# A change to a kernel

A Trainium2 kernel in raw Bass. Each change is traced through the code before it is run; then its result is given, and at the end why.

## The inputs

From the reference program:

~~~python
D_MODEL = 1024
BATCH = 1
SEQ = 512
DEPTH = 2
CHUNK = 64
N_META = 16
Q_BLOCK = 128
ROPE_THETA = 500000.0
NORM_EPS = 1e-6
POOL_WINDOWS = (2, 4, 8, 16)
POOL_GROUP = D_MODEL // 8
POOL_WIDTH = POOL_GROUP * len(POOL_WINDOWS)
DA_HEADS = 4
DA_DIM = 64
DA_VDIM = 2 * DA_DIM
DA_QK = DA_HEADS * 2 * DA_DIM
DA_WIDTH = DA_HEADS * DA_VDIM
DA_ROPE = DA_DIM // 4
DA_SUBLN_EPS = 1e-5
RW_HEAD = 64
RW_WIDTH = D_MODEL // 2
RW_HEADS = RW_WIDTH // RW_HEAD
RW_DECAY_LORA = 64
RW_A_LORA = 64
RW_GATE_LORA = 128
RW_SHIFT_WIDTH = 3 * RW_WIDTH + RW_DECAY_LORA + RW_A_LORA + RW_GATE_LORA
RW_SPLITS = (RW_WIDTH, 2 * RW_WIDTH, 3 * RW_WIDTH, 3 * RW_WIDTH + RW_DECAY_LORA,
             3 * RW_WIDTH + RW_DECAY_LORA + RW_A_LORA)
RW_GN_EPS = 64e-5
N_BRANCH = 3
BRANCH_WIDTH = 512
IN_PARTS = (POOL_WIDTH, DA_QK, DA_QK, DA_WIDTH, RW_SHIFT_WIDTH, N_BRANCH * D_MODEL)
IN_WIDTH = sum(IN_PARTS)
IN_SPLITS = tuple(int(s) for s in np.cumsum(IN_PARTS)[:-1])
D_FF = 2816
def setup_inputs(seed=0):
    out = dict(first_inputs(seed))
    for name, value in second_inputs(seed + 1).items():
        if name != "x":
            out[name + "_2"] = value
    return out
def setup_inputs(seed=0):
    import zlib
    import numpy as np
    out = dict(_drawn_inputs(seed))
    spreads = {}
    factors = {}
    for name, (base, spread) in spreads.items():
        noise = np.random.default_rng([zlib.crc32(name.encode()), seed]).standard_normal(out[name].shape)
        drawn = base * np.exp(spread * noise) if base else spread * noise
        out[name] = jnp.asarray(drawn.astype(out[name].dtype))
    for name, factor in factors.items():
        out[name] = (out[name] * factor).astype(out[name].dtype)
    return out
~~~

## The kernel

This version passes the check below. Parts that the changes do not touch are left out, as marked.

~~~python
import math
import numpy as np
import concourse.bass as bass
from concourse import mybir
from contextlib import ExitStack
F32 = mybir.dt.float32
F32R = mybir.dt.float32r
I32 = mybir.dt.int32
ALU = mybir.AluOpType
ACT = mybir.ActivationFunctionType
AX = mybir.AxisListType
MUL, ADD, SUB, MAX, MIN = ALU.mult, ALU.add, ALU.subtract, ALU.max, ALU.min
T = 528
# ... lines 14 to 22 left out
    at, n = {}, 0
    def add(name, w):
        nonlocal n
        at[name] = n
# ... lines 27 to 39 left out
    at, n = {}, 0
# ... lines 41 to 43 left out
        at[name] = (n, w)
# ... lines 45 to 47 left out
        at[name] = (m, w)
# ... lines 49 to 51 left out
def consts(block):
    at, n = const_plan()
# ... lines 54 to 100 left out
    return c[:, o:o + 1088 + NB].copy()
class Signal:
    def __init__(self, sem, step=1):
        self.sem, self.step, self.n, self.at, self.known = sem, step, 0, {}, False
    def done(self, key):
        self.n += self.step
        assert self.at.setdefault(key, self.n) == self.n, key
        return self.sem, self.step
# ... lines 109 to 113 left out
    def wait_ge(self, sem, value):
        if self.seen.get(sem.name, 0) < value:
            self.seen[sem.name] = value
            self.e.wait_ge(sem, value)
class Counting:
# ... lines 119 to 122 left out
    tensor_tensor_scan = preload_act_table_set = memset = reciprocal = activation = copy = sem_inc = op
# ... lines 124 to 130 left out
class Banks:
    def __init__(self, signals):
        self.s, self.at = signals, {}
        self.restart()
    def restart(self):
        self.by, self.next, self.lim = [None] * 8, 0, 8
# ... lines 137 to 144 left out
    def await_empty(self, w, b, n=1):
        for x in range(b, b + n):
            if self.by[x]:
                name, key = self.by[x]
                w.wait_ge(*self.s[name][key])
    def emptied_by(self, b, n, name, key):
        for x in range(b, b + n):
            self.by[x] = (name, key)
class Slabs:
    def __init__(self):
        self.rows, self.index, self.n = [], {}, 0
# ... lines 156 to 170 left out
        return sum(p[3] * p[5] for p in self.rows[i][0])
NRING = 5
NHIGH = 4
SLAB = 1024
AHEAD = 3
# ... lines 176 to 182 stand in the diff
        o, w = self.cat[name]
        return self.K[:, o:o + w]
    def col(self, name, i=0, l=None):
        o = self.cols_at[name if l is None else (name, l)] + i
        return self.COLS[:, o:o + 1]
# ... lines 188 to 194 left out
    def views(self, i):
        pieces, split, _, _, hs = self.slabs.rows[i]
        out, o = [], 0
        for p in pieces:
            n = p[3] * p[5]
            cut = [x[:, o:o + n].rearrange("p (k c) -> p k c", k=p[3])
                   for x in ((self.highR[:, hs], self.ringR[:, i % NRING]) if split else (self.ring[:, i % NRING],))]
# ... lines 202 to 207 left out
def high_parts(k, e, w, upto):
    while k.hi_at < min(upto, len(k.slabs.rows)):
        i = k.hi_at
        k.hi_at += 1
        if k.slabs.rows[i][1]:
# ... lines 213 to 218 left out
            e.copy(k.highR[:, hs, 0:n], k.ring[:, i % NRING, 0:n]).then_inc(*k.s["hi"].done(i))
def low_parts(k, e, w, name, upto):
    while k.lo_at[name] < min(upto, len(k.slabs.rows)):
        i = k.lo_at[name]
        k.lo_at[name] += 1
        if k.slabs.rows[i][1] and k.slabs.rows[i][2] == name:
            n, hs = k.slabs.size(i), k.slabs.rows[i][4]
            w.wait_ge(*k.s["hi"][i])
            e.tensor_tensor(k.ringR[:, i % NRING, 0:n], k.ring[:, i % NRING, 0:n],
                            k.highR[:, hs, 0:n].bitcast(F32), SUB).then_inc(*k.s[name].done(i))
def mm(e, out, lhsT, rhs, start, stop):
    return e.matmul(out, lhsT, rhs, start=start, stop=stop, skip_group_check=True)
def mm3(e, out, w, x, start, stop):
    mm(e, out, w[0], x[0], start, False)
    mm(e, out, w[0], x[1], False, False)
    return mm(e, out, w[1], x[0], False, stop)
def project(k, e, w, m0, rhs, b, n=T, first=True, last=True):
    nk, ins = w[0].shape[1], None
    for hi, (a, ln) in enumerate(HALVES[n]):
        for q in range(nk):
            ins = mm3(e, k.PS[:, b + hi, 0:ln], tuple(v[:, q, m0:m0 + 128] for v in w), rhs(q, a, ln),
                      first and q == 0, last and q == nk - 1)
    return ins
def project_two(k, e, w, slabs, rhs, made, at, n=T, cut=False):
    ins = [None, None]
    def product(i, q, hi):
# ... lines 245 to 247 left out
        ins[i] = mm3(e, k.PS[:, at[i] + hi, 0:ln], tuple(v[:, q, :] for v in k.views(slabs[i])[0]), rhs(q, a, ln),
                     q == 0, q == 7)
    for q in range(8):
        if cut and q == 0:
            w.wait_ge(*made("first"))
            for i in range(2):
                product(i, 0, 1)
        w.wait_ge(*made(q))
        for i in range(2):
            for hi in range(len(HALVES[n])):
                if not (cut and q == 0 and hi == 1):
                    product(i, q, hi)
    return ins
def colsum(k, e, mat, src, b, n=T, first=True, last=True):
    ins = None
    for hi, (a, ln) in enumerate(HALVES[n]):
        ins = mm(e, k.PS[:, b + hi, 0:ln], mat, src[:, a:a + ln], first, last)
    return ins
def rms_pe(k, e, w, st, dst, n, summed=True):
    s = k.s
    k.banks.await_empty(w, 0, 2)
    for q in (0, 7) if summed else range(8):
        w.wait_ge(*(s["rms_dve"][st, "sum", 6] if summed and q == 0 else s["rms_act"][st, "square", q]))
        for hi, (a, ln) in reversed(tuple(enumerate(HALVES[n]))):
            ins = mm(e, k.PS[:, hi, 0:ln], k.c("one"), dst(q)[:, a:a + ln], q == 0, q == 7)
# ... lines 273 to 301 left out
def pieces(q):
    return (("first", slice(264, T)), (0, slice(0, 264))) if q == 0 else ((q, slice(0, T)),)
def normed_act(k, e, w, st, dst, key):
    for q in range(8):
        for name, cols in pieces(q):
            w.wait_ge(*k.s["rms_dve"][st, "scaled", name])
            e.copy(dst(q)[:, cols], k.H[:, q, cols]).then_inc(*k.s["part_act"].done(key + (name,)))
def normed_dve(k, e, w, q, high, key):
    for name, cols in pieces(q):
        w.wait_ge(*k.s["part_act"][key + (name,)])
        e.tensor_tensor(k.HR[:, q, cols], k.H[:, q, cols], high(q)[:, cols].bitcast(F32), SUB).then_inc(
            *k.s["part_dve"].done(key + (name,)))
def rms_dve(k, e, w, st, src, dst, rs, gname, l, low=None):
    s = k.s
    for q in range(8):
        if low and q:
            low(q - 1)
        for name, cols in pieces(q) if low else ((q, slice(0, 512)),):
# ... lines 320 to 322 left out
    if low:
        low(7)
# ... lines 325 to 337 left out
def gate_pe(k, e, w, l, i):
# ... lines 339 to 345 left out
    for hi, (a, ln) in enumerate(HALVES[T - FIRST[l]]):
        k.banks.await_empty(w, 6 + hi)
        for q in range(8):
            ins = mm3(e, k.PS[:, 6 + hi, 0:ln], tuple(v[:, q, :] for v in wv), k.hx(q, FIRST[l] + a, ln), q == 0, q == 7)
# ... lines 350 to 356 left out
def pool_in_pe(k, e, w, l, g):
# ... lines 358 to 361 left out
    for hi, (a, ln) in enumerate(HALVES[T]):
        k.banks.await_empty(w, 6 + hi)
        for q in range(8):
            ins = mm3(e, k.PS[:, 6 + hi, 0:ln], tuple(v[:, q, :] for v in wv), k.hx(q, a, ln), q == 0, q == 7)
# ... lines 366 to 371 left out
def pool_out_pe(k, e, w, l, g):
# ... lines 373 to 377 left out
    for hi, (a, ln) in enumerate(HALVES[T]):
        k.banks.await_empty(w, 6 + hi)
        mm(e, k.PS[:, 6 + hi, 0:ln], pw[:, 0, :], k.pooled(g)[:, 16 + a:16 + a + ln], True, True).then_inc(
# ... lines 381 to 394 left out
def fill_act(k, e, w, l, at):
    s, f = k.s, k.fill[l]
    slabs, events = f.log[at]
    while k.fill_at["act"] < events:
# ... lines 399 to 415 left out
        elif what == "pool_in":
            w.wait_ge(*s["pool_pe"][l, i, "in", hi])
            w.wait_ge(*s["pool_dve"][l, "zero"])
            e.copy(k.UU[i][:, 16 + a:16 + a + ln], k.PS[:, 6 + hi, 0:ln]).then_inc(*s["pool_act"].done((l, i, "in", hi)))
# ... lines 420 to 425 left out
def fill_dve(k, e, w, l, at):
    s, f = k.s, k.fill[l]
    low_parts(k, e, w, "lo_dve", f.log[at][0] + AHEAD - 1)
    while k.fill_at["dve"] < f.log[at][1]:
# ... lines 430 to 446 left out
        e.scalar_tensor_tensor(out=dst[:, 16:544], in0=src[:, 16:544], scalar=1.0 / (2 << g), in1=u[:, 16:544],
                               op0=MUL, op1=SUB).then_inc(*s["pool_dve"].done((l, g, "body")))
        w.wait_ge(*s["pool_dve"][l, g, "body"])
        e.tensor_tensor(dst[:, 16:32], head, u[:, 16:32], SUB).then_inc(*s["pool_dve"].done((l, g, "pooled")))
# ... lines 451 to 453 left out
    s, banks = k.s, k.banks
    P, A, V = s["lin_pe"], s["lin_act"], s["lin_dve"]
# ... lines 456 to 495 left out
def inputs_act(k, e, w, l):
    s, at = k.s, k.banks.at
    P, A, V = s["lin_pe"], s["lin_act"], s["lin_dve"]
    for i in range(14):
# ... lines 500 to 524 left out
        e.copy(k.tv(k.raw[i % 2][:, 1:529]), k.pv(at[l, "in", i])).then_inc(*A.done((l, "raw", i)))
# ... lines 526 to 536 left out
def inputs_dve(k, e, w, l):
    s, at = k.s, k.banks.at
    P, A, V = s["lin_pe"], s["lin_act"], s["lin_dve"]
    for i in range(2):
        e.memset(k.raw[i][:, 0:1], 0.0).then_inc(*V.done((l, "zero", i)))
# ... lines 542 to 583 left out
    for i, m in enumerate(STEPS):
# ... lines 585 to 601 left out
        w.wait_ge(*A[l, "raw", i])
        e.tensor_tensor(k.dif[i % 2], r[:, 0:T], r[:, 1:529], SUB).then_inc(*V.done((l, "dif", i)))
# ... lines 604 to 633 left out
def core_pe(k, e, w, l, fill):
    s, banks = k.s, k.banks
    P, V, A = s["core_pe"], s["core_dve"], s["core_act"]
# ... lines 637 to 639 left out
    for j, (t0, n) in enumerate(TILES):
# ... lines 641 to 643 left out
        for kind, (src, by) in enumerate(((k.Vf, "core_act"), (k.BH, "core_act"), (k.Kf, "core_act"),
                                          (k.AH, "core_dve"))):
# ... lines 646 to 655 left out
        def product(name, left, right, by):
# ... lines 657 to 684 left out
        w.wait_ge(*A[key(("turned", 0))])
# ... lines 686 to 704 left out
        w.wait_ge(*V[key(("turned", 3))])
# ... lines 706 to 722 left out
        w.wait_ge(*A[key(("turned", 1))])
        w.wait_ge(*A[key(("turned", 2))])
# ... lines 725 to 768 left out
def core_act(k, e, w, l, fill):
    s, at = k.s, k.banks.at
    P, V, A = s["core_pe"], s["core_dve"], s["core_act"]
    U = k.U
    fill()
    for j, (t0, n) in enumerate(TILES):
# ... lines 775 to 778 left out
        for kind, dst in enumerate((k.VT, k.BT, k.KT)):
            w.wait_ge(*P[key(("turn", kind))])
            e.copy(dst[0:n], k.PS[0:n, at[key(("turn", kind))], :].rearrange("p (q x) -> p q x", q=4)).then_inc(
                *A.done(key(("turned", kind))))
        w.wait_ge(*P[key("D")])
        e.copy(k.bD[0:n, :, 0:cw], heads("D")).then_inc(*A.done(key("D")))
# ... lines 785 to 787 left out
        e.copy(k.bAT[0:n, :, 0:cw], heads("AT4")).then_inc(*A.done(key("AT4")))
        w.wait_ge(*P[key("C2")])
        e.copy(k.bC[0:n, :, 0:cw], heads("C2")).then_inc(*A.done(key("C2")))
        w.wait_ge(*P[key("NV")])
        e.copy(U[0][0:n, :, 64:128], k.PS[0:n, at[key("NV")], :].rearrange("p (h d) -> p h d", h=8)).then_inc(
# ... lines 793 to 797 left out
        e.copy(U[2 if j else 1][0:n], k.PS[0:n, b:b + 2, :].rearrange("p g (q x) -> p (g q) x", q=4)).then_inc(
# ... lines 799 to 807 left out
    s, at = k.s, k.banks.at
    P, V, A = s["core_pe"], s["core_dve"], s["core_act"]
# ... lines 810 to 929 left out
    s, at = k.s, k.banks.at
# ... lines 931 to 958 left out
def attention_pe(k, e, w, l, fill):
    s, banks = k.s, k.banks
    P, V, A = s["att_pe"], s["att_dve"], s["att_act"]
    def rotate(m):
        b = banks.place(w, (l, "rot", m), 2)
        w.wait_ge(*A[l, "raw", m])
# ... lines 965 to 975 left out
    for half in range(2):
# ... lines 977 to 992 left out
    mm(e, k.PS[:, 5, 0:2], k.c("one"), k.lp, True, True).then_inc(*P.done((l, "lambda")))
# ... lines 994 to 1008 left out
    def turned(u):
        j, h = UNITS[u]
        n = TILES[j][1]
        banks.await_empty(w, 4, 2)
        w.wait_ge(*V[l, "ab", u])
        for kt in range(j + 1):
            k0, kn = TILES[kt]
            out = k.PS[0:kn, 5, 0:n] if kt == 0 else k.PS[0:kn, 4, (kt - 1) * 128:(kt - 1) * 128 + n]
            ins = e.transpose(out, k.AB[u % 2][0:n, k0:k0 + kn], k.c("id")[0:n, 0:n])
        ins.then_inc(*P.done((l, "turned", u)))
# ... lines 1019 to 1046 left out
def attention_act(k, e, w, l, fill):
    s, at = k.s, k.banks.at
    P, V, A = s["att_pe"], s["att_dve"], s["att_act"]
    w.wait_ge(*s["post_dve"][l, "out", 3])
    for m in range(8):
# ... lines 1052 to 1055 left out
        e.copy(k.tv(k.raw_qk[m % 2]), k.pv(at[l, "qk", m])).then_inc(*A.done((l, "raw", m)))
    for half in range(2):
        for kh in range(2):
            high_parts(k, e, w, k.slabs.index["v", l, half, kh] + AHEAD)
        for j in (1, 3):
            n = TILES[j][1]
            w.wait_ge(*P[l, "v", half, 1, j])
            e.copy(k.VTa[0:n, j, half * 256:half * 256 + 256], k.PS[0:n, j, 0:256]).then_inc(
# ... lines 1064 to 1066 left out
    def turned(u):
        j, h = UNITS[u]
        n = TILES[j][1]
        w.wait_ge(*P[l, "turned", u])
        ins = e.copy(k.AT[u % 2][0:16, 0, 0:n], k.PS[0:16, 5, 0:n])
        if j:
            ins = e.copy(k.AT[u % 2][:, 1:j + 1, 0:n], k.PS[:, 4, 0:128 * j].rearrange("p (a t) -> p a t", a=j))
        ins.then_inc(*A.done((l, "at", u)))
# ... lines 1075 to 1093 left out
    for u in range(len(UNITS) + 1):
# ... lines 1095 to 1099 left out
        if u:
# ... lines 1101 to 1104 left out
            e.copy(k.BD[:, h, t0:t0 + n], k.PS[:, 4, 0:n]).then_inc(*A.done((l, "bd", u - 1)))
# ... lines 1106 to 1113 left out
    for q in range(4):
        e.copy(k.branch(2, q)[0], k.Rf[:, q]).then_inc(*s["part_act"].done((l, 2, q)))
        fill()
    w.wait_ge(*V[l, "out", 3])
    for it in range(3):
        regate(k, e, w, l, it)
    for q in range(4):
        e.copy(k.branch(1, q)[0], k.BD[:, q]).then_inc(*s["part_act"].done((l, 1, q)))
        fill()
def attention_dve(k, e, w, l, fill):
    s, at = k.s, k.banks.at
    P, V, A, G = s["att_pe"], s["att_dve"], s["att_act"], s["att_pool"]
# ... lines 1126 to 1129 left out
    def rotated(m):
        raw, rt = k.raw_qk[m % 2], k.rot_qk[m % 2]
# ... lines 1132 to 1151 left out
    for half in range(2):
# ... lines 1153 to 1160 left out
    e.tensor_tensor(k.lam, k.le[:, 0:1], k.le[:, 1:2], SUB).then_inc(*V.done((l, "lam0")))
    w.wait_ge(*V[l, "lam0"])
    e.tensor_scalar(k.lam, k.lam, linit, None, ADD).then_inc(*V.done((l, "lam")))
    def soft(u):
# ... lines 1165 to 1192 left out
        if u >= 2:
            w.wait_ge(*P[l, "turned", u - 2])
        w.wait_ge(*V[l, "second", u])
        e.scalar_tensor_tensor(out=k.AB[i][0:n, 0:nk], in0=k.EE[i][0:n, 0:nk], scalar=sc[0:n, 10:11],
                               in1=k.EE[i][0:n, T:T + nk], op0=MUL, op1=SUB).then_inc(*step("ab"))
# ... lines 1198 to 1212 left out
    for n, src in ((2, k.Rf), (1, k.BD)):
        for q in range(4):
            high, low = k.branch(n, q)
            w.wait_ge(*s["part_act"][l, n, q])
            e.tensor_tensor(low, src[:, q], high.bitcast(F32), SUB).then_inc(*s["part_dve"].done((l, n, q)))
            fill()
def attention_pool(k, e, w, l, fill):
# ... lines 1220 to 1222 left out
    for m in range(8):
        raw = k.raw_qk[m % 2]
        w.wait_ge(*s["att_act"][l, "raw", m])
        if m >= 4:
            w.wait_ge(*s["att_pe"][l, "rot", m])
        e.tensor_tensor(k.Qf[:, m] if m < 4 else raw, raw, k.c("cos"), MUL).then_inc(*s["att_pool"].done((l, "cos", m)))
# ... lines 1229 to 1245 left out
def layer_dve(k, e, w, l):
    low = lambda q: normed_dve(k, e, w, q, lambda q: k.XR[:, q], (l, "h"))
# ... lines 1248 to 1250 left out
    s, banks = k.s, k.banks
# ... lines 1252 to 1265 left out
    at = [banks.place(w, ("out", l, m), 2) for m in range(2)]
# ... lines 1267 to 1283 left out
def merge_act(k, e, w, l):
# ... lines 1285 to 1287 left out
    for q in range(4):
        w.wait_ge(*s["pool_act"][l, q, "out", 1])
        e.copy(k.branch(0, q)[0], k.UU[q][:, 16:544]).then_inc(*s["part_act"].done((l, 0, q)))
# ... lines 1291 to 1302 left out
def merge_dve(k, e, w, l):
    s, at = k.s, k.banks.at
    own, n_own = slice(FIRST[l], T), T - FIRST[l]
    low_parts(k, e, w, "lo_dve", k.slabs.index["branch", l, 0, BRANCHES[0]] + AHEAD)
    for q in range(4):
        high, low = k.branch(0, q)
        w.wait_ge(*s["part_act"][l, 0, q])
        e.tensor_tensor(low, k.UU[q][:, 16:544], high.bitcast(F32), SUB).then_inc(*s["part_dve"].done((l, 0, q)))
    for m in range(8):
# ... lines 1312 to 1325 left out
        e.scalar_tensor_tensor(out=k.MR[:, m, own], in0=k.MG[:, m, own], scalar=0.5, in1=k.MH[:, m, own].bitcast(F32),
                               op0=MUL, op1=SUB).then_inc(*s["part_dve"].done((l, "merged", m)))
# ... lines 1328 to 1349 left out
    s, banks = k.s, k.banks
# ... lines 1351 to 1357 left out
    s, at = k.s, k.banks.at
# ... lines 1359 to 1386 left out
    s, banks = k.s, k.banks
# ... lines 1388 to 1425 left out
def ffn_act(k, e, w, l):
    s, at = k.s, k.banks.at
    A = s["ffn_act"]
# ... lines 1429 to 1439 left out
    def part(f):
# ... lines 1441 to 1443 left out
        e.copy(k.gated(f)[0][:, own], k.HF[:, f, own]).then_inc(*s["part_act"].done((l, "hf", f)))
    for f in range(NFF):
        for p in range(2):
# ... lines 1447 to 1452 left out
            e.copy(k.tv(k.RW[f % 2][p][:, 2 + FIRST[l]:530], T - FIRST[l]), k.pv(at["up", l, f, p], T - FIRST[l])).then_inc(*A.done((l, "raw", f, p)))
# ... lines 1454 to 1471 left out
def ffn_dve(k, e, w, l):
    s, at = k.s, k.banks.at
    V = s["ffn_dve"]
# ... lines 1475 to 1480 left out
    low = lambda q: normed_dve(k, e, w, q, lambda q: k.HH[:, q], (l, "f"))
# ... lines 1482 to 1484 left out
    def part(f):
        w.wait_ge(*s["part_act"][l, "hf", f])
        high, low = k.gated(f)
        e.tensor_tensor(low[:, own], k.HF[:, f, own], high[:, own].bitcast(F32), SUB).then_inc(*s["part_dve"].done((l, "hf", f)))
    for f in range(NFF):
# ... lines 1490 to 1492 left out
        for p in range(2):
# ... lines 1494 to 1496 left out
            w.wait_ge(*s["ffn_act"][l, "raw", f, p])
# ... lines 1498 to 1541 left out
    s, banks = k.s, k.banks
# ... lines 1543 to 1545 left out
        ins = colsum(k, e, k.c("one"), src(q), b, 512, q == 0, q == nt - 1)
# ... lines 1547 to 1571 left out
def ln_dve(k, e, w, st, src, dst, rs, nt, width, after=None):
    s, at = k.s, k.banks.at
    V = s["ln_dve"]
# ... lines 1575 to 1588 left out
    A = k.s["ln_act"]
# ... lines 1590 to 1599 left out
    V = k.s["ln_dve"]
# ... lines 1601 to 1607 left out
    V = k.s["ln_dve"]
# ... lines 1609 to 1622 left out
def mixer_pe(k, e, w):
    s, banks = k.s, k.banks
# ... lines 1625 to 1643 left out
    P, V, A = s["hgrn_pe"], s["hgrn_dve"], s["hgrn_act"]
# ... lines 1645 to 1713 left out
    banks.next = 4
    for h in range(4):
        b = banks.place(w, ("norm", h), 1, 4)
        w.wait_ge(*A["square", h])
        mm(e, k.PS[:, b, 0:512], k.c("one"), k.SQ[:, h], True, True).then_inc(*P.done(("norm", h)))
# ... lines 1719 to 1723 left out
def out2_pe(k, e, w):
    s, banks = k.s, k.banks
# ... lines 1726 to 1738 left out
    def product(b, x, i, wv):
# ... lines 1740 to 1767 left out
def mixer_act(k, e, w):
    s, at = k.s, k.banks.at
    A, V, P = s["hgrn_act"], s["hgrn_dve"], s["hgrn_pe"]
    def high_u(q):
        w.wait_ge(*s["ln_act"]["mod1", q])
        e.copy(k.UHm[:, q], k.UU2[:, q]).then_inc(*s["part_act"].done(("u", q)))
# ... lines 1774 to 1790 left out
        elif kind in (0, 3):
# ... lines 1792 to 1811 left out
    for c in range(4):
        w.wait_ge(*P["VT", c])
        e.copy(k.VTm[:, c, :], k.PS[:, c, :]).then_inc(*A.done(("VT", c)))
# ... lines 1815 to 1820 left out
    for lev in range(4):
        if lev:
            w.wait_ge(*P["KT", lev - 1])
            e.copy(k.KT2[:, lev - 1, :], k.PS[:, 4 + 2 * (lev % 2), :]).then_inc(*A.done(("KT", lev - 1)))
# ... lines 1825 to 1833 left out
    def high(q):
# ... lines 1835 to 1838 left out
        e.copy(k.GHm[:, q], (k.OO if q < 4 else k.QF)[:, q % 4]).then_inc(*s["part_act"].done(("mixed", q)))
# ... lines 1840 to 1867 left out
def turned_act(k, e, w, i):
    s = k.s
    b = 2 * (i % 2)
    for part in range(2):
        w.wait_ge(*s["route_pe"]["turned", i])
        if i >= 2:
            w.wait_ge(*s["route_pe"]["router", i - 2])
        e.copy(k.uT[i % 2][:, 4 * part:4 * part + 4], k.PS[:, b + part, :].rearrange("p (q t) -> p q t", q=4)).then_inc(
            *s["route_act"].done(("turned", i, part)))
def mixer_dve(k, e, w):
    s, at = k.s, k.banks.at
    A, V, P, C = s["hgrn_act"], s["hgrn_dve"], s["hgrn_pe"], s["conv_dve"]
    def low_u(q):
        w.wait_ge(*s["part_act"]["u", q])
        e.tensor_tensor(k.URm[:, q], k.UU2[:, q], k.UHm[:, q].bitcast(F32), SUB).then_inc(
# ... lines 1883 to 1885 left out
    e.tensor_tensor(LB[:, 0], lb0, lb0, SUB).then_inc(*V.done(("lb", 0)))
# ... lines 1887 to 1891 left out
    e.tensor_tensor(LB[:, 3], LB[:, 2], LB[:, 2], SUB).then_inc(*V.done(("lb", 3)))
# ... lines 1893 to 1924 left out
    def spans(lev):
# ... lines 1926 to 1935 left out
        e.tensor_tensor(to_queries, upper, ref, SUB).then_inc(*V.done(("level", lev, "d")))
# ... lines 1937 to 1965 left out
        elif kind in (1, 3):
# ... lines 1967 to 2027 left out
    def low(q):
        w.wait_ge(*s["part_act"]["mixed", q])
        e.tensor_tensor(k.lowm[q // 4][:, q % 4], (k.OO if q < 4 else k.QF)[:, q % 4], k.GHm[:, q].bitcast(F32),
                        SUB).then_inc(*s["part_dve"].done(("mixed", q)))
# ... lines 2032 to 2082 left out
def mixer_pool(k, e, w):
# ... lines 2084 to 2087 left out
        part = {"g1": 16, "sh2": 24, "sc2": 32, "g2": 40}
# ... lines 2089 to 2100 left out
    for i in range(4):
        w.wait_ge(*s["ln_dve"]["mod2", "out", i])
        e.dma_start(k.ug[128 * i:128 * i + 128, :], k.u[i]).then_inc(*s["u_out"].done(i))
    w.wait_ge(*s["u_out"][3])
# ... lines 2105 to 2125 left out
def routing_pe(k, e, w):
    s, banks = k.s, k.banks
    rw = k.colr("router_w_2", 0, 128).rearrange("p (k e) -> p k e", k=8)
    banks.await_empty(w, 4)
    for i in range(4):
# ... lines 2131 to 2136 left out
        ins.then_inc(*s["route_pe"].done(("turned", i)))
        banks.emptied_by(b, 1, "route_act", ("turned", i, 0))
        banks.emptied_by(b + 1, 1, "route_act", ("turned", i, 1))
        for q in range(8):
            w.wait_ge(*s["route_act"]["turned", i, q // 4])
            ins = mm(e, k.PS[:, 4, 16 * i:16 * i + 16], k.uT[i % 2][:, q], rw[:, q, :], q == 0, q == 7)
# ... lines 2143 to 2145 left out
    w.wait_ge(*s["route_dve"]["select"])
    w.wait_ge(*s["load"]["cst2"])
    sel = q3(k.R[5])
    mm(e, k.PS[:, 5, 0:64], k.c("tri"), q1(k.R[5]), True, False)
    for i in range(4):
        ins = mm(e, k.PS[:, 5, 16 * i + 16:80].rearrange("p (t e) -> p t e", e=16), k.c("one"),
                 sel[:, i].unsqueeze(1).broadcast_to([128, 4 - i, 16]), False, i == 3)
    ins.then_inc(*s["route_pe"].done("slots"))
    banks.emptied_by(5, 1, "route_dve", "slots")
    def table():
        banks.await_empty(w, 6)
        for c in range(8):
            w.wait_ge(*s["route_dve"]["place", c // 4])
            ins = mm(e, k.PS[:, 6, 0:2 * NB], k.place[:, c], k.what[:, c], c == 0, c == 7)
        ins.then_inc(*s["route_pe"].done("table"))
        banks.emptied_by(6, 1, "route_dve", "weights")
    first_rows_pe(k, e, w, table)
def first_rows_pe(k, e, w, table):
    w.wait_ge(*k.s["route_dve"]["first slots"])
    for part in range(2):
        b = k.banks.place(w, ("block rows", 0, part))
        for q in range(4):
# ... lines 2168 to 2170 left out
            for i in range(4):
                ins = mm(e, k.PS[:, b, 128 * q:128 * q + 128], k.u[i][:, c:c + 128], k.hot[:, i], i == 0, i == 3)
        ins.then_inc(*k.s["moe_pe"].done((0, "rows", part)))
        k.banks.emptied_by(b, 1, "moe_dve", (0, "rows", part))
# ... lines 2175 to 2179 left out
def routing_dve(k, e, w):
# ... lines 2181 to 2190 left out
    D = s["route_dve"]
# ... lines 2192 to 2238 left out
    blocks, ci, first = k.r16[3:6]
# ... lines 2240 to 2243 left out
    e.tensor_reduce(blocks, k.over4, AX.X, ADD).then_inc(*t)
    t = step.after()
    e.tensor_tensor_scan(ci, k.c("one")[:, 0:16], blocks, 0.0, MUL, ADD).then_inc(*t)
    t = step.after()
    e.tensor_tensor(first, ci, blocks, SUB).then_inc(*t)
# ... lines 2249 to 2262 left out
    e.tensor_copy(k.eb[:, 0:1], k.eb0).then_inc(*D.done("first expert"))
# ... lines 2264 to 2276 left out
    e.tensor_tensor(k.within, k.past[:, :, 0:NB], k.past[:, :, 1:NB + 1], SUB).then_inc(*step.on())
# ... lines 2278 to 2282 left out
    for n in range(2):
        c = slice(4 * n, 4 * n + 4)
        e.tensor_tensor(k.place[:, c], k.nth[:, c].unsqueeze(2).broadcast_to([128, 4, 128]),
                        places.unsqueeze(1).broadcast_to([128, 4, 128]), ALU.is_equal).then_inc(*D.done(("place", n)))
    expert_low(k, e, w, 0)
# ... lines 2288 to 2290 left out
    expert_low(k, e, w, 1)
    w.wait_ge(*s["load"]["cst2"])
    step = Chain(w, D, "blocks")
# ... lines 2294 to 2301 left out
    e.tensor_copy(k.eb[:, 1:NB], k.ebf[:, 1:NB]).then_inc(*D.done("experts"))
    expert_low(k, e, w, 2)
    turn_dve(k, e, w, 0)
    e.tensor_copy(k.nblk, ci[:, 15:16]).then_inc(*D.done("count"))
    e.tensor_copy(k.idx, k.SL).then_inc(*D.done("index"))
NRAW = 16
# ... lines 2308 to 2314 stand in the diff
            raw, _, high = expert_slab(k, g)
# ... lines 2316 to 2332 stand in the diff
        w.wait_ge(*k.s["rows"][bk])
        for q in range(4):
            c = 512 * part + 128 * q
            ins = e.transpose(k.PS[:, b, q * 128:q * 128 + 128], k.GG[:, c:c + 128], k.c("id"))
        ins.then_inc(*k.s["moe_pe"].done((bk, "rows", part)))
        k.banks.emptied_by(b, 1, "moe_dve", (bk, "rows", part))
# ... lines 2339 to 2341 left out
def turn_act(k, e, w, bk):
    for part in range(2):
        src, (high, low) = rows_of(k, bk, part)
        if bk >= 2:
            w.wait_ge(*k.s["moe_pe"]["slab", 12 * (bk - 2) + 7])
        w.wait_ge(*k.s["moe_pe"][bk, "rows", part])
        e.copy(high, src).then_inc(*k.s["moe_act"].done((bk, "rows", part)))
def turn_dve(k, e, w, bk):
    for part in range(2):
        src, (high, low) = rows_of(k, bk, part)
        w.wait_ge(*k.s["moe_act"][bk, "rows", part])
        e.tensor_tensor(low, src, high.bitcast(F32), SUB).then_inc(*k.s["moe_dve"].done((bk, "rows", part)))
def block_pe(k, e, w, bk):
    s, banks = k.s, k.banks
    P, V = s["moe_pe"], s["moe_dve"]
    x = k.UB[bk % 2]
    g = 12 * bk
    def slab(i):
        w.wait_ge(*V["low", g + i])
        raw, low, high = expert_slab(k, g + i)
        return [v.rearrange("p (k n) -> p k n", k=2) for v in (high, low)]
    b = banks.place(w, ("gate", bk))
    for i in range(4):
# ... lines 2365 to 2367 left out
        for q in (2 * i, 2 * i + 1):
            ins = mm3(e, k.PS[:, b, :], (x[0][:, q, :], x[1][:, q, :]), (ws[0][:, q % 2], ws[1][:, q % 2]), q == 0, q == 7)
        ins.then_inc(*P.done(("slab", g + i)))
    banks.emptied_by(b, 1, "moe_act", (bk, "silu"))
    if bk + 1 < NB:
        turn_pe(k, e, w, bk + 1)
    def up(half, i):
        cols = slice(256 * half, 256 * half + 256)
        if i == 0:
            banks.place(w, ("up2", bk, half))
            banks.emptied_by(banks.at["up2", bk, half], 1, "moe_dve", (bk, "product", half))
        ws = slab(4 + i)
        for q in (2 * i, 2 * i + 1):
            ins = mm3(e, k.PS[:, banks.at["up2", bk, half], 0:256], (x[0][:, q, :], x[1][:, q, :]),
                      (ws[0][:, q % 2, cols], ws[1][:, q % 2, cols]), q == 0, q == 7)
        return ins
    def turn_product(half):
        b = banks.place(w, ("product", bk, half))
        w.wait_ge(*V[bk, "product", half])
        for i in range(2):
# ... lines 2388 to 2411 stand in the diff
    ins.then_inc(*P.done((bk, "first half")))
    for i in range(4):
        up(1, i).then_inc(*P.done(("slab", g + 4 + i)))
        if i == 1:
            turn_product(0)
    down(0)
    turn_product(1)
    for q in range(1, 4):
        down(q)
def block_act(k, e, w, bk):
    s, at = k.s, k.banks.at
    P, V, A = s["moe_pe"], s["moe_dve"], s["moe_act"]
    g = 12 * bk
    def turned(half):
# ... lines 2426 to 2435 stand in the diff
    k.both = False
    e.activation(k.SI, k.PS[:, at["gate", bk], :], ACT.Silu).then_inc(*A.done((bk, "silu")))
    if bk + 1 < NB:
        turn_act(k, e, w, bk + 1)
    expert_high(k, e, w, g + 12, g + 13, g + 14)
    turned(0)
    expert_high(k, e, w, g + 15)
    turned(1)
    expert_high(k, e, w, g + 16, g + 17)
    w.wait_ge(*V[bk, "out"])
    e.dma_start(k.ys[128 * bk:128 * bk + 128, :], k.YB[bk % 2]).then_inc(*s[f"result{bk % 2}"].done(bk))
def block_dve(k, e, w, bk):
    s, at = k.s, k.banks.at
    P, V, A = s["moe_pe"], s["moe_dve"], s["moe_act"]
    g = 12 * bk
    def product(half):
        cols = slice(256 * half, 256 * half + 256)
        if bk:
            w.wait_ge(*P[bk - 1, "turned", 1])
        w.wait_ge(*A[bk, "silu"])
# ... lines 2456 to 2467 stand in the diff
        turn_dve(k, e, w, bk + 1)
# ... lines 2469 to 2477 stand in the diff
    w.wait_ge(*P["slab", g + 11])
    e.scalar_tensor_tensor(out=two(k.YB[bk % 2]), in0=k.PS[:, at["down2", bk]:at["down2", bk] + 2, :],
                           scalar=k.WS[:, bk:bk + 1], in1=two(k.row["g2"]), op0=MUL, op1=MUL).then_inc(*V.done((bk, "out")))
def fetch_rows(k, e, w, bk):
    w.wait_ge(*k.s["moe_pe"][bk - 1, "rows", 1])
    e.indirect_dma_start(k.GG, None, k.ug, bass.IndirectOffsetOnAxis(ap=k.tok[:, bk:bk + 1], axis=0)).then_inc(
        *k.s["rows"].done(bk))
def block_pool(k, e, w, bk):
    if bk == 2:
        w.wait_ge(*k.s["u_out"][3])
        for i, name in ((3, "ln2_g"), (4, "ln2_b")):
            e.dma_start(k.row[name], k.rowsin[i].unsqueeze(0).broadcast_to([128, 1024])).then_inc(
# ... lines 2490 to 2495 stand in the diff
    for i in which:
        g = 12 * bk + i
        if g >= NRAW:
            w.wait_ge(*s["moe_pe"]["slab", g - NRAW])
        src = k.wmoe[i // 4, bass.ds(at, 1)].rearrange("a p n -> (a p) n")
        e.dma_start(expert_slab(k, g)[0], src[:, 1024 * (i % 4):1024 * (i % 4) + 1024]).then_inc(
            *s[f"expert{g % NRAW}"].done(g))
# ... lines 2503 to 2506 left out
def blocks(k, e, w, own, body, transfers=()):
    s = k.s
    for bk in range(MINB):
        body(k, e, w, bk)
    w.wait_ge(*s["route_dve"]["count"])
    used = e.value_load(k.nblk[0:1, 0:1], min_val=MINB, max_val=NB)
    def rest(bk):
        before = s[own].n if own else 0
        sent = {name: s[name].n for name in transfers}
        with e.If(used > bk):
            body(k, e, Awaits(e), bk)
            if bk + 1 < NB:
                rest(bk + 1)
        with e.Else():
            for name, n in sent.items():
                e.wait_ge(s[name].sem, n)
                for x in range(n, s[name].n, 16):
                    e.sem_inc(s[name].sem, 16)
            if own and s[own].n > before:
                e.wait_ge(s[own].sem, before)
                for x in range(before, s[own].n, 16):
                    e.sem_inc(s[own].sem, min(16, s[own].n - x))
    rest(MINB)
def blocks_sp(k, e, w):
    s = k.s
    w.wait_ge(*s["route_dve"]["first expert"])
    fetch_slabs(k, e, w, 0, range(12))
    w.wait_ge(*s["route_dve"]["experts"])
    fetch_slabs(k, e, w, 1, range(LEAD))
    for bk in range(1, MINB):
        fetch_sp(k, e, w, bk)
    w.wait_ge(*s["route_dve"]["count"])
    used = e.value_load(k.nblk[0:1, 0:1], min_val=MINB, max_val=NB)
    for bk in range(MINB, NB):
        names = [f"expert{g % NRAW}" for g in range(12 * bk + LEAD, min(12 * bk + LEAD + 12, 12 * NB))]
# ... lines 2542 to 2550 left out
def combine_pe(k, e, w):
    s = k.s
    def add(i, mat, x, first=False, last=False):
        for half in range(2):
            ins = mm(e, k.PS[:, k.banks.at["token sum", i] + half, :], mat, x[:, 512 * half:512 * half + 512], first, last)
        return ins
    w.wait_ge(*s["sum_dve"]["unit"])
# ... lines 2558 to 2560 left out
    for i in (1, 3):
        w.wait_ge(*s[f"gather{i}"][i])
        add(i, k.c("id"), k.GB[i][0])
        add(i, k.c("id"), k.GB[i][1], last=True).then_inc(*s["sum_pe"].done(i))
def combine_act(k, e, w):
    A = k.s["ln_act"]
    for i in range(4):
        if i % 2:
            b = k.banks.at["token sum", i]
            w.wait_ge(*k.s["sum_pe"][i])
# ... lines 2571 to 2576 left out
def combine_dve(k, e, w):
    s = k.s
    V = s["sum_dve"]
    w.wait_ge(*s["moe_dve"][NB - 1, "out"])
# ... lines 2581 to 2592 left out
    def normed(i):
# ... lines 2594 to 2599 left out
        for c in (slice(0, 512), slice(512, 1024)) if i == 3 else (slice(0, 1024),):
# ... lines 2601 to 2608 left out
def combine_pool(k, e, w):
# ... lines 2610 to 2612 left out
    w.wait_ge(*s["moe_dve"][NB - 1, "out"])
# ... lines 2614 to 2620 left out
    at = 0
# ... lines 2622 to 2626 left out
def program_pe(k, e):
# ... lines 2628 to 2642 left out
        k.banks.lim = 6
# ... lines 2644 to 2647 left out
        k.banks.lim = 8
# ... lines 2649 to 2653 left out
    blocks(k, e, w, "moe_pe", block_pe)
    combine_pe(k, e, w)
def program_act(k, e):
# ... lines 2657 to 2674 left out
    expert_high(k, e, w, *range(LEAD - 1))
    turn_act(k, e, w, 0)
    expert_high(k, e, w, LEAD - 1)
    blocks(k, e, w, "moe_act", block_act, ("result0", "result1"))
    combine_act(k, e, w)
def program_dve(k, e):
# ... lines 2681 to 2703 left out
    expert_low(k, e, w, *range(3, LEAD))
    blocks(k, e, w, "moe_dve", block_dve)
    combine_dve(k, e, w)
def program_pool(k, e):
# ... lines 2708 to 2711 left out
    for l in range(2):
# ... lines 2713 to 2716 left out
        for i in range(7):
            fill()
        attention_pool(k, e, w, l, fill)
        for i in range(k.fill[l].last_calls):
            fill()
        merge_pool(k, e, w, l)
# ... lines 2723 to 2729 stand in the diff
    e.dma_start(k.K[:, 0:384], k.cst[:, 0:384]).then_inc(*s["one"].done("all"))
    for i in range(4):
        c = slice(2 * T * i, 2 * T * i + 2 * T)
        e.dma_start(k.Xf[:, c], k.xin[:, c]).then_inc(*s[f"x{i}"].done("all"))
    off, nk = 0, const_plan()[1]
    for i, row in enumerate(k.slabs.rows):
# ... lines 2736 to 2747 left out
        if k.wts is not None:
            src = k.wts[off:off + 128 * n].rearrange("(p n) -> p n", n=n)
            e.dma_start(k.ring[:, i % NRING, 0:n], src).then_inc(*s[f"w{i % NRING}"].done(i))
# ... lines 2751 to 2755 left out
    for i in range(4):
        for c in (slice(0, 512), slice(512, 1024)) if i == 3 else (slice(0, 1024),):
            w.wait_ge(*s["ln_dve"]["ln2", "out", i, c.start])
            e.dma_start(k.outp[128 * i:128 * i + 128, c], k.GB[i][0][:, c]).then_inc(*s["out"].done((i, c.start)))
    w.wait_ge(*s["out"][3, 512])
SIGNALS = ("consts", "rms_pe", "rms_act", "rms_dve", "part_act", "part_dve", "hi", "lo_dve", "lo_pool", "gate_pe", "gate_act",
           "pool_pe", "pool_act", "pool_dve", "zero_pool", "lin_pe", "lin_act", "lin_dve",
           "core_pe", "core_act", "core_dve", "core_pool", "post_pe", "post_act",
           "post_dve", "att_pe", "att_act", "att_dve", "att_pool", "merge_pe", "merge_dve", "merge_pool", "out_pe",
# ... lines 2765 to 2771 stand in the diff
             *(f"expert{i}" for i in range(NRAW)), "w0", "w1", "w2", "w3", "w4")
def memory(nc, ctx, k):
    k.cat, nk = const_plan()
    k.cols_at, ncol = col_plan()
    sbt = lambda name, n: ctx.enter_context(nc.sbuf_tensor(name, [128, n], F32))[:, :]
# ... lines 2777 to 2784 left out
    k.PS = ctx.enter_context(nc.psum_tensor("PS", [128, 8, 512], F32))[:, :, :]
# ... lines 2786 to 2788 left out
    at = lambda name, kind, a, n: nc.alloc_sbuf_tensor_at(name, [128, n], kind, offset=base + 4 * a)[:, :]
    tiles = lambda x, n=8: x.rearrange("p (k t) -> p k t", k=n)
    k.Xf, k.Hf = at("X", F32, 0, 8 * T), at("H", F32, 8 * T, 8 * T)
    XRf, HRf = at("XR", F32R, 0, 8 * T), at("HR", F32R, 8 * T, 8 * T)
    k.X, k.H, k.XR, k.HR = [tiles(x) for x in (k.Xf, k.Hf, XRf, HRf)]
    rg, ar = 16 * T, 16 * T + nb
    ring, A = at("RING", F32, rg, nb), at("ARENA", F32, ar, 29600)
    ringR, highR = at("RINGR", F32R, rg, NRING * SLAB), at("HIGHR", F32R, rg + NRING * SLAB, NHIGH * SLAB)
    parts = {name: at(name, F32R, ar + a, n) for name, (a, n) in ARENA_R.items()}
    k.ring = tiles(ring[:, 0:NRING * SLAB], NRING)
    k.ringR, k.highR = tiles(ringR, NRING), tiles(highR, NHIGH)
# ... lines 2800 to 2803 left out
    (k.Rf, k.Kf, k.Vf, k.BV, k.AH, k.BH, k.T1, k.LD, k.AA, k.T2, k.T3, k.BB) = [
        tiles(A[:, 2112 * i:2112 * i + 2112], 4) for i in range(12)]
    k.WA, k.GL = A[:, 25344:25344 + T], A[:, 29600 - T:29600]
    k.raw = [A[:, 26400 + 530 * i:26400 + 530 * i + 529] for i in range(2)]
    k.dif = [A[:, 27460 + 530 * i:27460 + 530 * i + T] for i in range(2)]
    k.DE = tiles(k.small[:, 0:36], 4)
# ... lines 2810 to 2814 left out
    k.bA, k.bAT, k.bO, k.bNT, k.bC, k.bD, k.bP, k.bQ, k.bET = [tiles(buf()) for _ in range(9)]
    k.bPQ = tiles(buf(1024), 16)
    k.VT, k.BT, k.KT = [tiles(buf(), 4) for _ in range(3)]
    k.U = [tiles(buf(1024)) for _ in range(3)]
    k.FT, k.GT = [buf().rearrange("p (c q t) -> p c q t", c=2, q=4) for _ in range(2)]
    k.SB = [tiles(buf(256), 4) for _ in range(2)]
# ... lines 2821 to 2827 left out
    k.BD, k.Qf = tiles(buf(2112), 4), tiles(buf(2112), 4)
    k.KZa = buf(4224).rearrange("p (c a t) -> p c a t", c=2, a=4)
    k.KN, k.VTa = tiles(buf(2112), 4), tiles(buf(2560), 5)
    k.raw_qk, k.rot_qk = [buf(T) for _ in range(2)], [buf(T) for _ in range(2)]
    k.EE, k.AB = [buf(1056) for _ in range(2)], [buf(T) for _ in range(2)]
    k.AT = [tiles(buf(640), 5) for _ in range(2)]
# ... lines 2834 to 2838 left out
    k.MG = tiles(A[:, 6336:10560])
    k.SG = [A[:, 10560 + T * i:10560 + T * i + T] for i in range(3)]
    k.TM = [A[:, 10560 + T * (3 + i):10560 + T * (4 + i)] for i in range(2)]
    k.MR, k.MH = tiles(parts["ML"]), tiles(parts["MH"])
    UL = [parts["UL"][:, 544 * q + 16:544 * q + 544] for q in range(4)]
    UH, BL, BH = tiles(parts["PH"], 4), tiles(parts["BL"]), tiles(parts["BH"])
    k.branch = lambda n, q: ((UH[:, q], UL[q]), (BH[:, 4 + q], BL[:, 4 + q]), (BH[:, q], BL[:, q]))[n]
    k.HF, FL, FH = tiles(A[:, 0:NFF * T], NFF), tiles(parts["FL"], NFF), tiles(parts["FH"], 18)
    k.HH = tiles(parts["HH"])
# ... lines 2848 to 2853 left out
    f4 = lambda n=512: tiles(buf(4 * n), 4)
    k.XX, k.UU2, k.URm = tiles(k.Hf[:, 0:4096]), tiles(k.Xf[:, 0:4096]), tiles(XRf[:, 0:4096])
# ... lines 2856 to 2861 left out
    k.SQ = tiles(A[:, o - 2048:o], 4)
    k.QE, k.KE = tiles(k.Xf[:, 0:2048], 4), tiles(k.Xf[:, 2048:4096], 4)
    k.UHm = tiles(parts["UH"])
# ... lines 2865 to 2867 left out
    k.GHm, k.lowm = tiles(parts["GH"]), [tiles(parts[x], 4) for x in ("OL", "QL")]
    wide = lambda a, n: [A[:, a + 1024 * i:a + 1024 * i + 1024] for i in range(n)]
    k.z, k.whole, k.junk = wide(6144, 4), wide(11264, 2), A[:, 15360:16384]
    k.half = [A[:, 10240 + 512 * i:10752 + 512 * i] for i in range(2)]
    k.uT = [tiles(A[:, 13312 + 1024 * i:14336 + 1024 * i]) for i in range(2)]
# ... lines 2873 to 2877 left out
    k.NBm, k.LB, k.DEm = k.small[:, 610:620], tiles(k.small[:, 620:640], 5), tiles(k.small[:, 0:16], 4)
# ... lines 2879 to 2882 left out
    k.turn, k.picked, k.over4 = tiles(buf(128), 2), tiles(buf(128), 2), tiles(buf(64), 16)
    k.CS, k.SL, k.nth, k.WS = buf(8), buf(8), buf(8), buf(NB)
    k.past, k.within = tiles(buf(8 * NB + 8)), tiles(buf(8 * NB))
    k.what, k.place = tiles(buf(16 * NB)), tiles(A[:, 3976:5000])
    k.cmp3, k.ebf = tiles(buf(NB * 16), NB), buf(NB)
    k.ahead, k.eb0, k.SL0, k.hot = buf(16), buf(1), buf(8), tiles(buf(), 4)
    assert o <= 3976
    k.WL, k.WR = tiles(A[:, 5000:5000 + 1024 * NRAW], NRAW), tiles(parts["WR"], NRAW + 8)
    k.GB = [(k.WL[:, 2 * i], k.WL[:, 2 * i + 1]) for i in range(4)]
    k.YB = [ring[:, 5120 + 1024 * i:6144 + 1024 * i] for i in range(2)]
    k.GG = ring[:, 0:1024]
    UBR = at("UBR", F32R, rg + 1024, 4096)
# ... lines 2895 to 2903 stand in the diff
    k.modrow = dram("modrow", [48, 128])
def start_over(k):
    for x in k.s.values():
        x.n = 0
    k.slabs.restart()
    k.banks.restart()
# ... lines 2910 to 2919 left out
        k.slabs, k.banks = Slabs(), Banks(k.s)
# ... lines 2921 to 2933 left out
    at, n = col_plan()
# ... lines 2935 to 2961 left out
def pack_weights(slabs, inp):
    parts = []
    for pieces in slabs:
        cut = []
        for name, idx, k0, nk, c0, ncol in pieces:
            if name == "wa2":
                a = np.concatenate([inp["rw_w2"][idx[0]], inp["rw_a2"][idx[0]]], axis=0)
            elif name == "pool_w":
# ... lines 2970 to 2976 left out
        parts.append(np.concatenate(cut, axis=1).reshape(-1))
    return np.concatenate(parts)
# ... lines 2979 to 2998 left out
    rows = dr("rows", (5, 1024), "ExternalInput")
# ... lines 3000 to 3005 left out
~~~

## The check

Each version is built for the chip and then run in the instruction-level simulator with its race detector on. The run must end, and the outputs must be finite and agree with the reference within bounds. A version can fail by a data race, a semaphore race, a deadlock, NaN or inf, wrong values, a read of memory that it has not written, or a refusal by the build. The simulator fills memory that was never written with NaN and refuses most reads of bytes that still belong to an earlier tile. The race detector takes semaphore waits and drains, with what follows from them, as order. Queue order serves between TensorE's matmuls and transposes, except in the row-tile case below; on another engine it does not order a compute instruction's write after an earlier compute instruction's read, whatever the distance. It also counts as data races, when nothing orders them, two engines on one PSUM bank and 32-partition quadrant, reads included; two matmuls from different row tiles of one tiling mode into one bank and quadrant; and two Pool instructions in which different Q7 cores both read or both write the same 16 partitions, the cores being counted from each operand's start partition. A wait on an engine's compute instruction covers its earlier compute instructions. Most reads of SBUF or PSUM bytes last written under another tensor's name are refused, padding included.

## Change 1, to the kernel above

~~~diff
--- before.py
+++ after.py
@@ -176,7 +176,7 @@
 ARENA_R = {"ML": (6336, 8 * T), "MH": (13200, 8 * T), "FL": (0, NFF * T), "FH": (NFF * T, 18 * T),
            "UL": (22000, 2176), "PH": (4224, 2112), "BL": (0, 4224), "BH": (17424, 4224),
            "OL": (16504, 2048), "QL": (0, 2048), "GH": (2048, 4096), "HH": (29600 - 8 * T, 8 * T), "UH": (22648, 4096),
-           "HX": (3976, 1024), "WR": (5000, 24576)}
+           "HX": (3976, 1024), "HY": (2952, 1024), "WR": (5000, 24576)}
 class Kernel:
     kept = (T, 512)
     def c(self, name):
@@ -2308,7 +2308,7 @@
 LEAD = 6
 def expert_slab(k, g):
     i = g % 12
-    return k.WL[:, g % NRAW], k.WR[:, g % NRAW], k.WR[:, NRAW + i] if i < 8 else k.HX[i - 10] if i >= 10 else None
+    return k.WL[:, g % NRAW], k.WR[:, g % NRAW], k.WR[:, NRAW + i] if i < 8 else k.HX[i - 8]
 def expert_high(k, e, w, *which):
     for g in which:
         if g < 12 * NB:
@@ -2316,17 +2316,23 @@
             w.wait_ge(*k.s[f"expert{g % NRAW}"][g])
             if g >= 12:
                 w.wait_ge(*k.s["moe_pe"]["slab", g - 12])
+            elif g == 8:
+                w.wait_ge(*k.s["route_dve"]["index"])
+                w.wait_ge(*k.s["moe_pe"][0, "rows", 1])
+            elif g == 9:
+                w.wait_ge(*k.s["u_out"][2])
+                w.wait_ge(*k.s["moe_pe"][0, "rows", 1])
             elif g == 10:
                 w.wait_ge(*k.s["u_out"][3])
             elif g == 11:
                 w.wait_ge(*k.s["route_pe"]["table"])
             e.copy(high, raw).then_inc(*k.s["moe_act"].done(("high", g)))
-def expert_low(k, e, w, *which):
+def expert_low(k, e, w, *which, by="moe_dve"):
     for g in which:
         if g < 12 * NB:
             raw, low, high = expert_slab(k, g)
             w.wait_ge(*k.s["moe_act"]["high", g])
-            e.tensor_tensor(low, raw, high.bitcast(F32), SUB).then_inc(*k.s["moe_dve"].done(("low", g)))
+            e.tensor_tensor(low, raw, high.bitcast(F32), SUB).then_inc(*k.s[by].done(("low", g)))
 def turn_pe(k, e, w, bk):
     for part in range(2):
         b = k.banks.place(w, ("block rows", bk, part))
@@ -2388,24 +2394,17 @@
             q = 2 * half + i
             ins = e.transpose(k.PS[:, b, 128 * i:128 * i + 128], k.HB[:, 128 * q:128 * q + 128], k.c("id"))
         ins.then_inc(*P.done((bk, "turned", half)))
-        banks.emptied_by(b, 1, "moe_dve" if half else "moe_act", (bk, "turned", half))
+        banks.emptied_by(b, 1, "moe_dve", (bk, "turned", half))
     def down(q):
         if q == 0:
             banks.place(w, ("down2", bk), 2)
             banks.emptied_by(banks.at["down2", bk], 2, "moe_dve", (bk, "out"))
         raw, low, high = expert_slab(k, g + 8 + q)
-        if q < 2:
-            w.wait_ge(*s["moe_act"][bk, "turned", 0])
-            w.wait_ge(*s[f"expert{(g + 8 + q) % NRAW}"][g + 8 + q])
-        else:
-            w.wait_ge(*V[bk, "turned", 1])
-            w.wait_ge(*V["low", g + 8 + q])
+        w.wait_ge(*V[bk, "turned", q // 2])
+        w.wait_ge(*(s["moe_pool"] if q < 2 else V)["low", g + 8 + q])
         for half in range(2):
             out, c = k.PS[:, banks.at["down2", bk] + half, :], slice(512 * half, 512 * half + 512)
-            if q < 2:
-                ins = mm(e, out, k.HT2[:, q, :], raw[:, c], q == 0, False)
-            else:
-                ins = mm3(e, out, (k.HTH[:, q - 2], k.HTL[:, q - 2]), (high[:, c], low[:, c]), False, q == 3)
+            ins = mm3(e, out, (k.HTH[:, q], k.HTL[:, q]), (high[:, c], low[:, c]), q == 0, q == 3)
         ins.then_inc(*P.done(("slab", g + 8 + q)))
     for i in range(4):
         ins = up(0, i)
@@ -2426,10 +2425,9 @@
         if bk:
             w.wait_ge(*P["slab", g - 1])
         w.wait_ge(*P[bk, "turned", half])
-        e.copy(k.HTH if half else k.HT2,
-               k.PS[:, at["product", bk, half], 0:256].rearrange("p (k t) -> p k t", k=2)).then_inc(
+        e.copy(k.HTH[:, 2 * half:2 * half + 2], k.PS[:, at["product", bk, half], 0:256].rearrange("p (k t) -> p k t", k=2)).then_inc(
             *A.done((bk, "turned", half)))
-    expert_high(k, e, w, g + 6, g + 7, g + 10, g + 11)
+    expert_high(k, e, w, *range(g + 6, g + 12))
     if bk:
         w.wait_ge(*V[bk - 1, "product", 1])
     w.wait_ge(*P["slab", g + 3])
@@ -2456,12 +2454,14 @@
         w.wait_ge(*(P["slab", g + 7] if half else P[bk, "first half"]))
         e.tensor_tensor(k.HB[:, cols], k.PS[:, at["up2", bk, half], 0:256], k.SI[:, cols], MUL).then_inc(
             *V.done((bk, "product", half)))
-    def turned():
-        at_product = k.PS[:, at["product", bk, 1], 0:256].rearrange("p (k t) -> p k t", k=2)
+    def turned(half):
+        at_product = k.PS[:, at["product", bk, half], 0:256].rearrange("p (k t) -> p k t", k=2)
+        part = slice(2 * half, 2 * half + 2)
         if bk:
             w.wait_ge(*P["slab", g - 1])
-        w.wait_ge(*A[bk, "turned", 1])
-        e.tensor_tensor(k.HTL, at_product, k.HTH.bitcast(F32), SUB).then_inc(*V.done((bk, "turned", 1)))
+        w.wait_ge(*A[bk, "turned", half])
+        e.tensor_tensor(k.HTL[:, part], at_product, k.HTH[:, part].bitcast(F32), SUB).then_inc(
+            *V.done((bk, "turned", half)))
     w.wait_ge(*s["row_d"]["g2"])
     expert_low(k, e, w, g + 6, g + 7, g + 10, g + 11)
     if bk + 1 < NB:
@@ -2469,9 +2469,10 @@
     expert_low(k, e, w, g + 12)
     product(0)
     expert_low(k, e, w, g + 13)
+    turned(0)
     product(1)
     expert_low(k, e, w, g + 14)
-    turned()
+    turned(1)
     expert_low(k, e, w, g + 15, g + 16, g + 17)
     if bk >= 2:
         w.wait_ge(*s[f"result{bk % 2}"][bk - 2])
@@ -2490,6 +2491,7 @@
                 *k.s["row_c"].done(name))
     if bk + 1 < NB:
         fetch_rows(k, e, w, bk + 1)
+    expert_low(k, e, w, 12 * bk + 8, 12 * bk + 9, by="moe_pool")
 def fetch_slabs(k, e, w, bk, which):
     s = k.s
     at = e.value_load(k.eb[0:1, bk:bk + 1], min_val=0, max_val=15)
@@ -2723,7 +2725,7 @@
         ffn_pool(k, e, w, l)
     mixer_pool(k, e, w)
     w.wait_ge(*s["route_dve"]["tokens"])
-    blocks(k, e, w, None, block_pool)
+    blocks(k, e, w, "moe_pool", block_pool)
     combine_pool(k, e, w)
 def program_sp(k, e):
     w, s = Awaits(e), k.s
@@ -2765,7 +2767,7 @@
            "out_dve", "up_pe", "down_pe", "down_dve", "ffn_act", "ffn_dve", "ffn_pool", "ada_pe", "ada_dve", "ln_pe",
            "ln_act", "ln_dve", "in2_pe", "in2_act", "in2_dve", "conv_dve", "hgrn_pe", "hgrn_act", "hgrn_dve",
            "row_pe", "row_dve", "out2_pe", "out2_dve", "route_pe", "route_act", "route_dve", "moe_pe", "moe_act",
-           "moe_dve", "sum_dve", "sum_pe")
+           "moe_dve", "moe_pool", "sum_dve", "sum_pe")
 TRANSFERS = ("load", "one", "cols", "x0", "x1", "x2", "x3", "gate_out0", "gate_out1", "regate0", "regate1", "regate2", "zero_results", "kept",
              "reload", "row_mod", "row_a", "row_b", "row_c", "row_d", "u_out", "gather0", "gather1", "gather2", "gather3",
              "rows", "result0", "result1", "out",
@@ -2895,9 +2897,8 @@
     k.UB = [[tiles(UBR[:, 2048 * i + 1024 * x:2048 * i + 1024 * x + 1024]) for x in range(2)] for i in range(2)]
     k.HB, k.SI = ring[:, 7168:7680], ring[:, 8704:9216]
     k.unit = k.SI[:, 0:128]
-    k.HT2 = tiles(ring[:, 7680:7936], 2)
-    k.HTH, k.HTL = [tiles(at(name, F32R, rg + a, 256), 2) for name, a in (("HTH", 7936), ("HTL", 8192))]
-    k.HX = [at("HXH", F32R, 8 * T + 3072, 1024), parts["HX"]]
+    k.HTH, k.HTL = [tiles(at(name, F32R, rg + a, 512), 4) for name, a in (("HTH", 7680), ("HTL", 8192))]
+    k.HX = [parts["HY"], at("HXG", F32R, 8 * T + 2048, 1024), at("HXH", F32R, 8 * T + 3072, 1024), parts["HX"]]
     dram = lambda name, shape: nc.dram_tensor(name, shape, F32).ap()
     k.gates, k.xkeep = dram("gates", [48, 128, T]), dram("xkeep", [128, 8 * T])
     k.ug, k.ys = dram("ug", [512, 1024]), dram("ys", [NB * 128, 1024])
~~~

### Trace

1. The hunks, in order.
- ARENA_R gains "HY" at arena columns 2952..3976, F32R.
- `expert_slab` gives slabs 8..11 high buffers `k.HX[0..3]`.
- `expert_high` gains first-use waits for g == 8 (`route_dve` "index", `moe_pe` (0,"rows",1)) and g == 9 (`u_out`[2], the same rows).
- `expert_low` takes `by`.
- `down` uses `mm3` for all four q, waiting on `V[bk,"turned",q//2]` and, for q < 2, `moe_pool`.
- ACT `turned` writes `k.HTH[:, 2*half:2*half+2]`, and ACT splits g+6..g+11.
- DVE `turned(half)` runs twice. The product bank is emptied by `moe_dve`.
- `block_pool` adds two `expert_low` calls on Pool. `blocks` owns "moe_pool", which joins SIGNALS.
- HT2 goes. HTH and HTL become 512 wide at ring 7680 and 8192. HX has four members, with HXG at H columns 2048..3072.

2. Ring space. HB is 7168..7680, HTH 7680..8192, HTL 8192..8704 and SI 8704..9216. YB ends at 7168. The four ranges touch without overlapping, and the old HT2/HTH/HTL span is exactly 7680..8448 plus the hole up to 8704. No printed name keeps that hole.

3. Does HY overwrite anything still live? `k.place` starts at 3976, and `assert o <= 3976` bounds the small buffers below it. Counting back from the end: `hot` (512 by the default size, which is not printed), SL0 8, eb0 1, ahead 16, ebf NB, cmp3 16·NB, what 16·NB. Before these come within 8·NB, past 8·NB+8, and then WS. WS is read in every block by `scalar=k.WS[:, bk:bk + 1]`. With NB = 16, as an example, what follows WS is 16+256+256+128+136+25+512 = 1329, so WS ends no later than 2647, below 2952. With NB = 12 it ends by 2843. For any plausible NB, WS stays clear.
The printed readers of `hot` are the first-row matmuls, and g == 8 waits on `moe_pe` (0,"rows",1). The DVE readers of ebf and cmp3 come before "index", the last instruction printed in `routing_dve`. `what` is read by the table matmuls. Where `table()` is called lies in lines left out, as does the DVE "weights" step that reads its result. Nothing printed shows a failure here.

4. Does waiting for "index" on ACT make a cycle? `routing_dve` needs ACT highs 0..2 and `turn_act(0)`. `program_act` issues `expert_high(0..4)`, `turn_act(0)` and high 5 before `blocks`. Slab 8 comes after all of them, so "index" never depends on slab 8. No cycle.

5. The Pool stream. In block 0, `fetch_rows(1)` waits for `moe_pe[0,"rows",1]`, then lows 8 and 9 wait for ACT highs 8 and 9. In block bk, highs 12bk+8 and +9 wait for slabs 12(bk-1)+8 and +9, which the previous block's `down(0)` and `down(1)` finish. The row DMA for bk+1 is issued before the Pool subtracts, so `turn_pe(bk+1)` is not held behind them. Pool reads only SBUF and writes low in place over raw. Slot g%16 is reloaded only after PE's "slab" g, and PE waits for `moe_pool` low before that.
In the `Else` branch Pool waits for `before` and adds the remaining counts in steps of at most 16. It is the only engine that increments that semaphore, and its waiters sit inside matching `If`s.

6. The DVE order: `product(0)`, low g+13, `turned(0)`, `product(1)`, low g+14, `turned(1)`. `turned(0)` needs ACT's copy, which needs PE's `turn_product(0)`, issued after `up(1,1)`. That product waits only for `product(0)`. ACT reaches `turned(0)` after highs g+12..g+14, which need slabs g..g+2. `product(1)` needs slab g+7, which PE reaches without waiting for `turned(0)`. The order has no cycle.
HTL and HTH rewrites wait for slab g-1. The product bank is read by ACT and then by DVE under `A[bk,"turned",half]`, and is released by the later reader.

7. Operands. HTH, HTL, high and low are all F32R, and `mm3` already took such pairs for q = 2, 3. The start flag is set on the first product of q == 0 in each down bank, and stop on the last of q == 3. The two halves are separate banks. That closes the product itself.

8. HXG over H columns 2048..3072. Slab 10's HXH sits at 3072..4096 and waits for `u_out`[3], which fits u[i] standing at H columns 1024·i; the definition of `k.u` is left out. PE's reads of u are covered: `turn_act(0)` already waits for (0,"rows",1). The other reader is the Pool DMA to `k.ug`. Where the ln2 rows land is left out too.

9. What does `w.wait_ge(*k.s["u_out"][2])` wait for? The writer loop is:
`for i in range(4): w.wait_ge(*s["ln_dve"]["mod2","out",i]); e.dma_start(k.ug[...], k.u[i]).then_inc(*s["u_out"].done(i))`.
All four DMAs add 16 to one semaphore: the totals are 16, 32, 48, 64. Between two trips Pool waits only for DVE's next output, never for `u_out` itself. So DMAs 2 and 3 can be in flight together. `u_out`[2] is the value 48.
Can 48 be reached with DMA 2 unfinished? The Trainium skill's page "DMA: Bandwidth & Descriptors" says up to 16 engines post their +1 separately, that only the full count means landed, and that two DMAs in flight on one semaphore let a later one's increments fill an earlier one's count. For example, 32 from DMAs 0 and 1, 10 from DMA 2 and 6 from DMA 3 make 48. The wait passes on different increments, while DMA 2 may still be reading u[2].

10. Is that wait covered by something earlier? `Awaits.wait_ge` skips only if the same engine has seen at least 48 on that semaphore. ACT's printed order is g = 8, then 9 (48), then 10 (64), so the 64 comes too late. Pool itself waits for `u_out`[3] after its loop. A path from there to ACT would need DVE's "index" or PE's rows to depend on a later Pool action. The printed waits before "index" are on `route_pe`, `moe_act` and `load` "cst2". Which engine issues cst2, and lines 2105 to 2125, are left out. No printed line gives that order.
Every other wait printed on u_out names its total, [3]; x0..x3, gather0..3, result0/1 and the expert slots each have their own semaphore. The new wait is the only printed one on a partial count of DMAs in flight together.

11. Weighing. Layout, types, the Pool stream and the dependency order hold in the printed lines. The fault is the intermediate wait for 48 on a semaphore shared by four unordered DMAs, with an ACT write into HXG behind it. It is met in block 0 at slab 9. The expected report is a semaphore race at that wait, with a data race on u[2] as its consequence. A left-out order from Pool's full wait to ACT is the main way this could still pass.

Verdict before the run: it fails with a semaphore race (chance of passing: 16 in 100).

### Result

The version failed with a semaphore race.

~~~text
SemaphoreRace: Activation (I-26628) waits for semaphore $185 s_u_out >= 48, which can be met by Pool (I-34158) (incremented it to 16), Pool (I-34160) (incremented it to 32), Pool (I-34162) (incremented it to 48) and also by Pool (I-34160) (incremented it to 32), Pool (I-34162) (incremented it to 48), Pool (I-34164) (incremented it to 64): on hardware the wait may pass after either.
~~~

## Trying a fix

Step 9 found it: Activation I-26628 is slab 9's `u_out`[2] wait for 48. Pool I-34164, which brings the total to 64, can replace I-34158. The repair must count all four DMAs, so wait for `[3]`; no other printed wait names a partial `u_out` total.

~~~diff
--- before.py
+++ after.py
@@ -2321,5 +2321,5 @@
                 w.wait_ge(*k.s["moe_pe"][0, "rows", 1])
             elif g == 9:
-                w.wait_ge(*k.s["u_out"][2])
+                w.wait_ge(*k.s["u_out"][3])
                 w.wait_ge(*k.s["moe_pe"][0, "rows", 1])
             elif g == 10:
~~~

The total 64 needs every increment of all four DMAs, so no other set can meet the wait, and u[2] has been read before HXG is written. Slab 10 already needed 64 on ACT, and Pool's DMAs wait only for `ln_dve`, so no cycle appears. What could still fail is hidden behind the first fault: where the ln2 rows land against HXG, and which small buffers HY covers, rest on left-out lines. Chance of passing: 82 in 100.

The patched version passed the check.

The run confirms the cause of the first try: at 64 every increment of the four DMAs is counted, and no report remains (not run on a chip). The patch cures the fault and keeps the whole change. It gives up only the chance for slab 9's copy to start before the fourth DMA ends. Slab 10's wait in the same function now adds nothing on ACT. No other printed `u_out` wait needs mending. The try said that the repair must count all four DMAs, which is too strict. A semaphore of its own for each DMA would also do, and so would a Pool wait for `u_out`[2] before the fourth DMA is issued, since the fourth increment would then come after the three that the wait counts.

## Why change 1 failed

An increment that a wait did not count is safe if it is ordered after the wait, or after the increments that the wait counted. The fourth DMA's increment is neither. The message shows this, and the Trainium skill's page "DMA: Bandwidth & Descriptors" gives the ground: of two DMAs in flight on one semaphore, the later one's engine completions can fill the earlier one's count.

Before the change the printed waits on `u_out` all named `[3]`, the full total. The same page reports that a reader behind such a wait saw stale data on trn2. Here the harm would be a write: if `k.u[2]` shares its columns with HXG, `e.copy(high, raw)` for slab 9 could overwrite rows that a DMA still reads into `k.ug` (not run on a chip; the definition of `k.u` is left out).

The trace in hindsight. The forecast was right, by the real cause. Step 9 decided it: its totals recount correctly, and its example of 48 from 32, 10 and 6 also holds, though the message counts whole DMAs. Step 1 is wrong in one count: `block_pool` gains one `expert_low` call, which makes two subtractions, not two calls. Step 6 says that `turn_product(0)` waits only for `product(0)`, but it first calls `banks.place(w, ...)`, whose body is left out and which may wait for the bank; the patched run showed no deadlock there. Step 10 lists `route_pe` among the printed waits before "index", but no line printed in `routing_dve` waits on it; the verdict does not rest on that. The result settles step 10's doubt: no left-out order kept 48 unambiguous. The patched version keeps the HY and HXG layout, the Pool subtractions and the split order, so the points left open in steps 3 and 8 drew no report. Step 3 rested on assumed NB values and a default size not printed, step 8 on the left-out definition of `k.u`, and step 10 on left-out lines.

To carry over. When a change adds a wait on a semaphore that is raised more than once, look at each increment that the value does not count. If it can fill the count of one that the wait counts, it must be ordered after the wait, or after the increments that the wait counts. Where it is neither, as with several DMAs in flight together, wait for a total that includes it or give it a semaphore of its own.
